# A change to a kernel

A Trainium2 kernel in raw Bass. Each change is traced through the code before it is run; then its result is given, and at the end why.

## The inputs

From the reference program:

~~~python
D_MODEL = 1024
BATCH = 1
SEQ = 256
DEPTH = 2
GRID_W = 64
CTX_LEN = 256
ROPE_BASE = 10000.0
LN_EPS = 1e-5
DEEPNORM_ALPHA = (2 * DEPTH) ** 0.25
DEEPNORM_BETA = (8 * DEPTH) ** -0.25
N_EVEN = (DEPTH + 1) // 2
N_ODD = DEPTH // 2
H_A = 4
DK_A = D_MODEL // 8
DV_A = D_MODEL // 8
CHUNK_A = 128
RET_EXP_FWD = 5.0
RET_EXP_BWD = 5.5
H_B = 4
DK_B = D_MODEL // 16
DV_B = D_MODEL // 8
GLA_RANK = 16
GLA_TAU = 16.0
CHUNK_B = 64
AB_SPLITS = (H_A * DK_A, H_A * DK_A, H_A * DV_A, H_A * DV_A,
             H_B * DK_B, H_B * DK_B, H_B * DV_B, H_B * DV_B, GLA_RANK, GLA_RANK)
AB_IN = sum(AB_SPLITS)
AB_OUT = H_A * DV_A + H_B * DV_B
H_C = 8
DH_C = D_MODEL // 16
DV_C = 2 * DH_C
Q_BLOCK = 128
C_SPLITS = (H_C * 2 * DH_C, H_C * 2 * DH_C, H_C * DV_C)
C_IN = sum(C_SPLITS)
C_OUT = H_C * DV_C
LAMBDA_STD = 0.1
N_GROUPS = 4
EXPERTS_PER_GROUP = 8
N_EXPERTS = N_GROUPS * EXPERTS_PER_GROUP
TOP_K_EXPERT = 2
D_EXPERT = D_MODEL // 2
MOE_BLOCK = 128
N_ODD_2 = DEPTH // 2
def setup_inputs(seed=0):
    out = dict(first_inputs(seed))
    for name, value in second_inputs(seed + 1).items():
        if name != "x":
            out[name + "_2"] = value
    return out
def setup_inputs(seed=0):
    import zlib
    import numpy as np
    out = dict(_drawn_inputs(seed))
    spreads = {}
    factors = {'ada_b': 7.418,
     'ln1_b': 3.44,
     'ln2_b': 3.356,
     'ab_w_lr_f': 7.678,
     'ab_b_lr_f': 24.279,
     'ab_w_lr_b': 6.684,
     'ab_b_lr_b': 8.0,
     'ab_gn_a': 8.0,
     'ab_gn_b': 8.0,
     'c_lq1': 7.359,
     'c_lk1': 6.981,
     'c_lq2': 8.0,
     'c_lk2': 6.637,
     'c_subln_g': 8.0,
     'moe_b_grp': 8.0,
     'moe_b_rexp': 8.0,
     'ctx_2': 4.907,
     'a_q_ln_g_2': 8.0,
     'a_kv_ln_g_2': 8.0,
     'a_w_uq_2': 2.962,
     'a_w_uk_2': 3.304,
     'a_q_norm_g_2': 8.0,
     'a_k_norm_g_2': 8.0,
     'b_conf_dw_b_2': 8.0,
     'b_conf_ln_g_2': 42.873,
     'b_conf_ln_b_2': 119.047,
     'norm2_g_2': 5.653}
    for name, (base, spread) in spreads.items():
        noise = np.random.default_rng([zlib.crc32(name.encode()), seed]).standard_normal(out[name].shape)
        drawn = base * np.exp(spread * noise) if base else spread * noise
        out[name] = jnp.asarray(drawn.astype(out[name].dtype))
    for name, factor in factors.items():
        out[name] = (out[name] * factor).astype(out[name].dtype)
    return out
~~~

## The kernel

This version passes the check below. Parts that the changes do not touch are left out, as marked.

~~~python
from contextlib import ExitStack
import itertools
import math
import numpy as np
import concourse.bass as bass
from concourse import mybir
from concourse.alu_op_type import AluOpType as ALU
F32 = mybir.dt.float32
BF16 = mybir.dt.bfloat16
I32 = mybir.dt.int32
U32 = mybir.dt.uint32
ACT = mybir.ActivationFunctionType
AX_X = mybir.AxisListType.X
P = 128
# ... lines 15 to 21 left out
AB_SUMS, C_SUMS, PICK = 14336, 12288, 22528
KT = D // P
SEQ = 256
T = 2 * SEQ
# ... lines 26 to 35 left out
S = 64
# ... lines 37 to 86 left out
def misc_tables():
    j, i = np.arange(P)[:, None], np.arange(P)[None, :]
    return np.concatenate([np.eye(P), (j < i) * 1.0, np.ones((P, P)), np.tile(np.arange(P), (P, 1)),
# ... lines 90 to 101 left out
    def at(self, k):
        return self.base + k
# ... lines 104 to 111 left out
class Program:
    def __init__(self, nc, ctx, I, out):
        self.nc, self.I, self.out = nc, I, out
# ... lines 115 to 121 left out
        self.bank = [ctx.enter_context(nc.psum_tensor(f"bank{i}", [P, 512], F32)) for i in range(8)]
# ... lines 123 to 126 left out
        self.misc = sb("misc", 5 * P)
# ... lines 128 to 132 left out
        self.ident = self.misc[:, 0:P]
        self.before = self.misc[:, P:2 * P]
        self.ones = self.misc[:, 2 * P:3 * P]
        self.iota = self.misc[:, 3 * P:4 * P]
        self.mean_of = self.misc[:, 4 * P:5 * P]
# ... lines 138 to 144 left out
        self.dve_chain = count("dve_chain")
# ... lines 146 to 191 left out
        while len(self.place) < min(upto, len(self.W)) and self.released:
            s, sem, value = self.released.pop(0)
            self.place.append((s, self.slot_loads[s], sem, value))
            self.slot_loads[s] += 1
    def slot(self, i):
        self.assign(i + 1)
        _, k, n = self.W[i]
        s = self.place[i][0]
        return self.ring[:, s * SLOT:s * SLOT + k * n].rearrange("p (k n) -> p k n", k=k)
    def feed(self, sp, most=None):
        self.assign(len(self.W))
        upto = len(self.place) if most is None else min(len(self.place), self.sent + most)
        while self.sent < upto:
            i = self.sent
            s, _, sem, value = self.place[i]
            if sem is not None:
                sp.wait_ge(sem, value)
            sp.dma_start(self.slot(i), self.W[i][0]).then_inc(self.loaded[s], 16)
            self.sent += 1
    def arrived(self, pe, i):
# ... lines 212 to 217 stand in the diff
        for dst, src in pairs:
            pool.dma_start(dst, src, allow_slow_non_contiguous=True).then_inc(self.params_in.up(16), 16)
    def A(self, off, n):
        assert off + n <= ARENA, (off, n)
        return self.arena[:, off:off + n]
    def st_linear(self, lhsT, chunks, dest):
        nc = self.nc
        groups = []
        for ci, (ns, tiles, _) in enumerate(chunks):
            for n, m in enumerate(tiles):
                groups.append((ci, m, 4 * (ci % 2) + n, len(groups) % 2 == 0))
        def out_of(g):
            c = self.act_done if groups[g][3] else self.dve_done
            return c.sem, c.at(sum(x[3] == groups[g][3] for x in groups[:g + 1]))
        with self.stage() as block:
            @block.tensor
            def _(pe):
                g0 = 0
                for ci, (ns, tiles, ncols) in enumerate(chunks):
                    kts = sum(self.W[self.used + j][1] for j in range(ns))
                    kt = 0
                    for j in range(ns):
                        self.arrived(pe, self.used)
                        sl, kk = self.slot(self.used), self.W[self.used][1]
                        for n, m in enumerate(tiles):
# ... lines 243 to 246 left out
                            for k in range(kk):
                                mm = nc.tensor.matmul(self.bank[bank][:, 0:ncols], lhsT(m, kt + k), sl[:, k, 0:ncols],
# ... lines 249 to 311 left out
    def st_linear_hosting(self, lhsT, chunks, dest, rounds, sums, on_pe=(), lead=0, unmix=None, tables=None, beside=None):
# ... lines 313 to 316 left out
        after, at = [], 0
# ... lines 318 to 334 left out
        with self.stage() as block:
            @block.tensor
            def _(pe):
# ... lines 338 to 356 left out
                def add_up(n):
# ... lines 358 to 360 left out
                    for v in range(vecs[n]):
                        ones = self.ones[:, 0:32] if vecs[n] == 1 else self.A(PICK + 16 * (1 - v), 32)
                        for j in range(4):
                            mm = nc.tensor.matmul(self.bank[6 + n % 2][32 * j:32 * j + 32, :], ones, total(n, v)[:, 512 * j:512 * j + 512],
# ... lines 365 to 484 left out
    def st_transpose(self, src, nt, put, prep=None, nb=KT, bw=P, scale=1.0):
# ... lines 486 to 489 left out
        with self.stage() as block:
            def taken(eng, n):
                eng.wait_ge(self.pe_done.sem, self.pe_done.at(n + 1))
                t, g, k = groups[n]
                return put(t, g), dims(self.bank[n][0:bw, :], [P, k], [1, P])
            @block.vector
            def _(dve):
                link = self.linker(dve, self.dve_chain)
                if prep:
                    self.mod_here(dve)
                    for t in range(nt):
                        prep(link, t).then_inc(self.dve_done.up(), 1)
                for n in range(1, len(groups), 2):
                    dst, bank = taken(dve, n)
                    nc.vector.tensor_scalar(dst, bank, scale, None, ALU.mult)
            @block.scalar
            def _(act):
                for n in range(0, len(groups), 2):
                    dst, bank = taken(act, n)
                    nc.scalar.activation(dst, bank, ACT.Copy, scale=scale)
            @block.tensor
# ... lines 511 to 516 stand in the diff
                        mm = nc.tensor.transpose(self.bank[n][0:bw, q * P:(q + 1) * P],
                                                 src(t)[:, k * bw:(k + 1) * bw], self.ident)
                    mm.then_inc(self.pe_done.up(), 1)
    def put_mixed(self, t, half):
        return dims(self.actT[:, 4 * half * T + 64 * t:], [T, 4], [SEQ, 2], [1, 64])
    def put_pure(self, t, half):
        return dims(self.actT[:, 4 * half * T + P * t:], [T, 4], [1, P])
    def put_for_mixed(self, t, half):
        return dims(self.actT[:, 4 * half * T + (t % 2) * SEQ + 64 * (t // 2):], [T, 4], [P, 2], [1, 64])
    def x_tile(self, t):
        return self.xres[:, t * D:(t + 1) * D]
    def mod_row(self, i):
        return self.mod[:, i * D:(i + 1) * D]
    def modulated(self, dst, i_shift):
        nc = self.nc
        def prep(link, t):
            link(nc.vector.scalar_tensor_tensor(dst(t), self.mod_row(i_shift + 1), 1.0, self.x_tile(t), ALU.add, ALU.mult))
            return nc.vector.tensor_tensor(dst(t), dst(t), self.mod_row(i_shift), ALU.add)
        return prep
    def rstd(self, pool, n, waits):
        pool.wait_ge(self.dve_done.sem, waits)
# ... lines 538 to 570 left out
        self.nc.gpsimd.tensor_tensor(self.stat[:, s:s + 1], self.stat[:, s:s + 1], self.pw[:, 0:1], ALU.pow).then_inc(self.pool_done.up(), 1)
    def mean_at(self, i):
        return self.stat[:, 64 + 2 * i:65 + 2 * i]
    def st_start(self):
        nc, I = self.nc, self.I
        vecs = [I["c"], I["c_ctx"], I["c_2"], I["c_ctx_2"]]
        WIDE, RAW = 20480, 21504
        vec_in, bias_in, x_in = (self.sem[n] for n in ("vec_in", "bias_in", "x_in"))
        with self.stage() as block:
            @block.tensor
            def _(pe):
                pe.wait_ge(vec_in.sem, vec_in.at(80))
                nc.tensor.transpose(self.bank[7][:, 0:32], self.arena[0:32, RAW:RAW + P], self.ident[0:32, 0:32]).then_inc(self.pe_done.up(), 1)
                pe.wait_ge(self.dve_done.sem, self.dve_done.at(1))
                for k in range(KT):
                    self.arrived(pe, self.used)
                    sl = self.slot(self.used)
                    for n in range(4):
                        mm = nc.tensor.matmul(self.bank[n][:, :], self.arena[:, WIDE + k * P:WIDE + (k + 1) * P],
                                              sl[:, 0, 512 * n:512 * n + 512], start=(k == 0), stop=(k == KT - 1))
                    c = self.pe_done if k == KT - 1 else self.weights_used
# ... lines 592 to 597 stand in the diff
            @block.gpsimd
            def _(pool):
                nc.gpsimd.memset(self.pw[:, :], -0.5)
            @block.scalar
            def _(act):
                for v, src in enumerate(vecs):
                    act.dma_start(self.arena[8 * v:8 * v + 8, RAW:RAW + P],
                                  bass.AP(tensor=src.tensor, offset=src.offset, ap=[[P, KT], [1, P]])).then_inc(vec_in.up(16), 16)
                act.dma_start(self.misc[:, :], I["k_misc"]).then_inc(vec_in.up(16), 16)
                act.dma_start(self.mod[:, 0:2048], rows_to_all(I["ada_b"][0][0:2048], 2048)).then_inc(bias_in.up(16), 16)
                for s, n in enumerate(("x", "ctx")):
                    act.dma_start(self.xres[64 * s:64 * s + 64, :].rearrange("p (t d) -> p t d", t=4),
                                  I[n][0].rearrange("(t p) d -> p t d", p=64)).then_inc(x_in.up(16), 16)
                act.wait_ge(self.pe_done.sem, self.pe_done.at(1))
                nc.scalar.activation(self.cols[:, 0:32], self.bank[7][:, 0:32], ACT.Silu).then_inc(self.act_done.up(), 1)
            @block.vector
            def _(dve):
                dve.wait_ge(self.act_done.sem, self.act_done.at(1))
                for v in range(2):
                    ins = nc.vector.tensor_copy(dims(self.arena[:, WIDE + 64 * v:], [P, KT], [1, 64]),
# ... lines 618 to 639 left out
    def mixer_ab(self):
        nc, I, A, bank, actT, mod, stat, sm = self.nc, self.I, self.A, self.bank, self.actT, self.mod, self.stat, self.sem
        O, VA, G, LA, VB, LRT, QBT, QAT, TMP, GT = 0, 4096, 6144, 10240, 12288, 14336, 14848, 16896, 20992, 23040
        QKB, ROPE, BLR, WLR, GN = LA, 4096, 4608, 5120, 3072
        QD, KD, KTT, KTOK = (QAT, TMP), (QAT + 1024, TMP + 1024), (QAT + 2048, VA), (QAT + 3072, VA + 1024)
# ... lines 645 to 649 left out
        S_, at, up = self.signals(*names)
# ... lines 651 to 682 left out
        with self.stage() as block:
            @block.tensor
            def _(pe):
                def turn_o(n, t, half, b):
                    for q in range(4):
                        mm = nc.tensor.transpose(bank[b][:, q * P:(q + 1) * P], A(O + t * D + half * 512 + q * P, P), self.ident)
# ... lines 689 to 717 left out
                def turn_keys(p):
                    for d in range(2):
# ... lines 720 to 722 left out
                        for t in range(4):
                            mm = nc.tensor.transpose(bank[turn_bank[p][d]][:, t * P:(t + 1) * P], A(KTT[p] + d * T + t * P, P), self.ident)
# ... lines 725 to 773 left out
                for t in range(4):
                    for q in range(4):
                        mm = nc.tensor.transpose(bank[3 + t][:, q * P:(q + 1) * P], A(QKB + t * 512 + q * P, P), self.ident)
# ... lines 777 to 801 left out
                score(3)
                mix(2)
                pe.wait_ge(*at("la_ready", 1))
                for b in range(3):
                    sums(0, b)
                mix(3)
                for b in (3, 4):
                    sums(0, b)
                turn_keys(0)
                make_states(0)
                make_att(0)
                for b in range(4):
                    pe.wait_ge(*at("att_ready", (1, 3, 2, 4)[b]))
                    sums(1, b)
                pe.wait_ge(*at("chain_done", 1))
                for h in range(2):
                    for t in range(4):
                        attend(0, h, t, bank[4 + h][:, t * P:(t + 1) * P], t == 0)
                for t in range(4):
                    add_states(0, t, lambda h: bank[4 + h][:, t * P:(t + 1) * P], "c_made" if t == 3 else None, True)
                sums(1, 4)
                turn_keys(1)
                make_states(1)
# ... lines 825 to 830 stand in the diff
                        attend(1, h, t, combined(t, h), True)
                for t in last:
                    add_states(1, t, lambda h: combined(t, h), "c_made", False)
                for n, t in enumerate(last):
                    pe.wait_ge(*at("tile_ready", n + 1))
                    for g in range(2):
                        for q in range(4):
                            mm = nc.tensor.transpose(bank[2 * n + g][:, q * P:(q + 1) * P], group(t, 4 * g + q), self.ident)
                        mm.then_inc(*up("tile_turned"))
            @block.sync
            def _(sp):
                self.feed(sp)
                sp.wait_ge(self.pool_done.sem, self.pool_done.at(1))
                sp.dma_start(self.made[NE * S:MADE, :].rearrange("(p r) (h d) -> p (r h) d", p=P, h=2),
                             dims(self.scx[:, 512:1024], [0, 2 * OVB * S // P], [1, 512])).then_inc(self.cleared, 16)
            @block.gpsimd
            def _(pool):
                nc.gpsimd.memset(self.scx[:, 512:1024], 0.0).then_inc(self.pool_done.up(), 1)
                pool.wait_ge(*at("lr_done", 1))
                self.load_params(pool, [(actT[:, GN:GN + 512], rows_to_all(I["ab_gn_a"][0], 512)),
                                        (actT[:, GN + 512:GN + D], rows_to_all(I["ab_gn_b"][0], 512))])
                def power(k, free):
                    pool.wait_ge(*at("power_in", k + 1))
                    nc.gpsimd.tensor_tensor(dims(stat[:, free[0]:], *free[1]), dims(stat[:, free[0]:], *free[1]), dims(self.pw[:, 0:], *free[1]),
                                            ALU.pow).then_inc(self.pool_done.up(), 1)
                power(0, (0, ([8, 4], [1, 4])))
                power(1, (4, ([8, 4], [1, 2])))
# ... lines 858 to 920 left out
            def _(dve):
# ... lines 922 to 932 left out
                def apply_decay(p):
                    qt, kt = QBT + p * T, QBT + 2 * T + p * T
                    for n in range(6):
                        dve.wait_ge(*at("exp_out", 8 * p + n + 1))
                        d, what = n // 3, n % 3
                        to, of = ((QD[p], qt), (KD[p], kt), (KTT[p], kt))[what]
                        V_.scalar_tensor_tensor(A(to + d * T, T), A(KTOK[p] + 512 * (n % 2), 512), 0.125 if what == 0 else 1.0,
# ... lines 940 to 1052 left out
    def moe(self, layer, nt):
        nc, I, A = self.nc, self.I, self.A
# ... lines 1055 to 1064 left out
        X, bank, sm, stat = AX_X, self.bank, self.sem, self.stat
# ... lines 1066 to 1070 left out
        with self.stage() as block:
            @block.tensor
            def _(pe):
# ... lines 1074 to 1086 left out
                def turn(t):
                    pe.wait_ge(z_ready.sem, z_ready.at(t + 1))
                    if t:
                        pe.wait_ge(zT_ready.sem, zT_ready.at(t))
                    for g in range(2):
                        for q in range(4):
                            k = 4 * g + q
                            mm = nc.tensor.transpose(bank[4 + g][:, q * P:(q + 1) * P], z_t(t)[:, k * P:(k + 1) * P], self.ident)
                        mm.then_inc(z_turned.up(), 1)
                def route(t):
                    pe.wait_ge(zT_ready.sem, zT_ready.at(t + 1))
                    for k in range(KT):
                        mm = nc.tensor.matmul(bank[6][:, 64 * t:64 * t + 36], tok(t, k), A(WR + 36 * k, 36), start=(k == 0), stop=(k == KT - 1))
                    return mm
                project(0)
                pe.wait_ge(self.params_in.sem, self.params_in.at(96))
                for t in range(1, nt):
                    project(t)
                    turn(t - 1)
                    route(t - 1)
# ... lines 1107 to 1118 stand in the diff
                    self.load_mod(sp, 1, 0, 2, (0, 1))
                first_pair = self.pair_sources(layer, 0, NE // 2)
                for n in range(2):
                    src, k, _ = first_pair[R + 2 + n]
                    sp.dma_start(A(OVW + n * SLOT, SLOT).rearrange("p (k n) -> p k n", k=k), src).then_inc(self.spare_in[layer][2 + n], 16)
                self.feed(sp)
                sp.wait_ge(self.cleared, 16)
            @block.gpsimd
            def _(pool):
                wr = A(WR, 288).rearrange("p (k n) -> p k n", k=KT)
                self.load_params(pool, [
                    (A(G1, D), rows_to_all(I["ln1_g"][layer], D)), (A(B1, D), rows_to_all(I["ln1_b"][layer], D)),
                    (wr[:, :, 0:NG], I["moe_w_grp"][layer].rearrange("(k p) n -> p k n", p=P)),
                    (wr[:, :, NG:36], I["moe_w_rexp"][layer].rearrange("(k p) n -> p k n", p=P)),
                    (A(BL, NG), rows_to_all(I["moe_b_grp"][layer], NG)), (A(BL + NG, NE), rows_to_all(I["moe_b_rexp"][layer], NE))])
                for t in range(nt):
                    self.power(pool, t, stat_ready.sem, stat_ready.at(t + 1))
            @block.scalar
            def _(act):
                def take_turned(t):
# ... lines 1139 to 1261 left out
    def experts(self, layer, nt, part, at):
        nc, A, bank, sc = self.nc, self.A, self.bank, self.ex[layer]
        YS, RS, PK, XS, SG, HH, HT, _ = MOE_BUFFERS
# ... lines 1265 to 1272 left out
        earlier = [self.place[start + m][1] for m in range(R)]
# ... lines 1274 to 1276 left out
        both = [self.ring[:, first_of(m) * SLOT:(max(home[m], home[m + 1]) + 1) * SLOT] for m in (0, 2, 4)] + [
            self.actT[:, 0:2 * SLOT], A(OVW, 2 * SLOT), A(0, 2 * SLOT)]
# ... lines 1279 to 1283 left out
        with self.stage() as block:
            @block.tensor
            def _(pe):
# ... lines 1287 to 1300 left out
                def pair(p, first, arrived):
# ... lines 1302 to 1315 left out
                    for f in range(4):
                        mm = nc.tensor.transpose(bank[0][:, f * P:(f + 1) * P], A(HH + f * P, P), self.ident)
                    mm.then_inc(sc["turned"], 1)
                    pe.wait_ge(sc["hT"], p + (first + 1))
                    pe.wait_ge(sc["made"], p + (first + 1))
                    for j in range(2):
                        arrived(p, 8 + 2 * j)
                        arrived(p, 9 + 2 * j)
                        for half in range(2):
                            for f in range(2):
                                for q in range(4):
                                    mm = nc.tensor.matmul(bank[4 + half][Q * q:Q * q + Q, :], A(HT + P * (2 * j + f) + Q * q, Q),
                                                          weights(4 + j, own, q, f * D + half * 512, 512), start=(j == 0 and f == 0),
                                                          stop=(j == 1 and f == 1))
                        mm.then_inc(sc["used"], 1)
                pe.wait_ge(sc["picked"], 1)
                gather_pair()
                pe.wait_ge(sc["split"], 1)
                with pe.Fori(0, PAIRS) as p:
                    pair(p, 0, main_arrived)
                pe.wait_ge(sc["tables"], 1)
                there = blocks(pe)
# ... lines 1338 to 1343 stand in the diff
                def load_main(m, source):
                    src, k, n = source
                    sp.dma_start(view(m, k), src).then_inc(self.loaded[home[m]] if m < R else self.spare_in[layer][m - R], 16)
                assert self.sent == len(self.place) == start + R and R == 6 and not self.released
                first = self.pair_sources(layer, 0, NE // 2)
                for m in (R, R + 1, R + 4, R + 5):
                    load_main(m, first[m])
                sp.wait_ge(sc["split"], 1)
                with sp.Fori(0, PAIRS - 1) as p:
                    a, b = [sp.value_load(A(off, NE // 2)[0:1, bass.ds(p + 1, 1)].bitcast(I32), min_val=0, max_val=NE - 1) for off in (EA, EB)]
                    later = self.pair_sources(layer, a, b)
                    for m in range(2 * R):
                        if m % 2 == 0:
                            sp.wait_ge(sc["used"], p * 6 + (m // 2 + 1))
                        load_main(m, later[m])
                self.sent = self.used = start + 2 * R * PAIRS
                self.place += [None] * (2 * R * PAIRS - R)
                for m in range(R):
                    self.slot_loads[home[m]] = earlier[m] + PAIRS
                    self.released.append((home[m], None, 0))
                sp.wait_ge(sc["tables"], 1)
# ... lines 1365 to 1552 left out
        I, A = self.I, self.A
# ... lines 1554 to 1584 left out
    def st_rows(self, layer, nt, IDX, C1):
        nc, I, A, bank, stat, sm = self.nc, self.I, self.A, self.bank, self.stat, self.sem
        row = lambda r, t: self.fetched(nt, r, t)
        stat_ready, z_ready, z_turned, x_normed, row_scaled = (sm[n] for n in ("stat_ready", "z_ready", "z_turned", "x_normed", "row_scaled"))
        turns = list(range(4)) if layer == 0 else [2, 3, 0, 1]
        put = self.put_mixed if layer == 0 else self.put_pure
        source = lambda t: A(CTX[t - 2], D) if layer and t >= 2 else row(0, t)
        to = lambda n, g: bank[2 * n + g if layer == 0 else (0, 2, 6, 0)[n] + g]
        with self.stage() as block:
            @block.gpsimd
            def _(pool):
                for t in range(2, nt):
                    self.fetch(pool, nt, IDX, t)
                if layer:
                    self.load_params(pool, [
                        (A(MLA_GAIN, 384), rows_to_all(I["a_q_ln_g_2"][0], 384)), (A(MLA_GAIN + 384, 256), rows_to_all(I["a_kv_ln_g_2"][0], 256)),
                        (A(MLA_GAIN + 640, 96), rows_to_all(I["a_q_norm_g_2"][0], 96)), (A(MLA_GAIN + 736, 96), rows_to_all(I["a_k_norm_g_2"][0], 96)),
                        (A(MLA_ROPE, 128).rearrange("p (t n) -> p t n", t=2), I["k_rope_m"].rearrange("(t p) n -> p t n", p=P)),
                        (A(MLA_DFT, 1024), I["k_dft_tok"]), (A(MLA_DFT + 1024, 256), I["k_dft_ch"])])
                for t in range(nt):
                    self.power(pool, t, stat_ready.sem, stat_ready.at(t + 1))
                if layer:
                    for t in range(nt):
                        self.power(pool, 4 + t, x_normed.sem, x_normed.at(t + 1))
# ... lines 1609 to 1618 stand in the diff
                        for q in range(4):
                            k = 4 * g + q
                            mm = nc.tensor.transpose(to(n, g)[:, q * P:(q + 1) * P], source(t)[:, k * P:(k + 1) * P], self.ident)
                        mm.then_inc(z_turned.up(), 1)
            @block.scalar
            def _(act):
                if layer == 0:
                    for t in range(nt):
                        act.wait_ge(self.rows_in[t], 32)
                        nc.scalar.activation(row(0, t), row(0, t), ACT.Copy, scale=A(C1 + t, 1)).then_inc(row_scaled.up(), 1)
                for n, t in enumerate(turns):
                    for g in range(2):
                        act.wait_ge(z_turned.sem, z_turned.at(2 * n + g + 1))
                        nc.scalar.activation(put(t, g), dims(to(n, g)[:, :], [P, 4], [1, P]), ACT.Copy).then_inc(sm["zT_ready"].up(), 1)
            @block.sync
            def _(sp):
                if layer:
                    self.feed(sp, 2)
                for t in range(nt):
                    sp.wait_ge(self.rows_in[t], 32 * (layer + 1))
# ... lines 1639 to 1683 left out
    def overflow_tables(self, link, nt):
# ... lines 1685 to 1700 left out
        link(V_.tensor_tensor_scan(A(CUM, NE), self.ones[:, 0:NE], A(NB, NE), 0.0, ALU.mult, ALU.add))
# ... lines 1702 to 1722 left out
    def st_attention(self, n, ncomp, operands, value, scale, dv, out_at, P0, lam=None, gain=None):
        nc, A, sm, bank, stat = self.nc, self.A, self.sem, self.bank, self.stat
# ... lines 1725 to 1731 left out
        source = (lambda i: mixed(i)) if ncomp == 2 else (lambda i: prob(i, 0))
        with self.stage() as block:
            @block.tensor
            def _(pe):
                def scores(i):
                    if i >= 2:
                        pe.wait_ge(exp_done.sem, exp_done.at(i - 1))
                    for c in range(ncomp):
# ... lines 1740 to 1742 left out
                def turn(i):
                    pe.wait_ge(mix_done.sem, mix_done.at(i + 1))
                    if i >= 2:
                        pe.wait_ge(aT_ready.sem, aT_ready.at(i - 1))
                    for j in range(4):
                        mm = nc.tensor.transpose(bank[4 + i % 2][:, j * P:(j + 1) * P], source(i)[:, j * P:(j + 1) * P], self.ident)
                    mm.then_inc(turned.up(), 1)
                def values(i):
                    pe.wait_ge(aT_ready.sem, aT_ready.at(i + 1))
                    if i >= 2:
                        pe.wait_ge(o_out.sem, o_out.at(i - 1))
                    for j in range(4):
                        mm = nc.tensor.matmul(bank[6 + i % 2][:, 0:dv], aT(i)[:, j * P:(j + 1) * P], value(i, j),
                                              start=(j == 0), stop=(j == 3))
                    mm.then_inc(o_done.up(), 1)
                scores(0)
                scores(1)
                for i in range(n):
                    if i + 2 < n:
                        scores(i + 2)
# ... lines 1763 to 1769 stand in the diff
                def maxima(i):
                    dve.wait_ge(score_done.sem, score_done.at(i + 1))
                    if i >= 2:
                        dve.wait_ge(exp_done.sem, exp_done.at(i - 1))
                    for c in range(ncomp):
                        ins = nc.vector.tensor_reduce(small(i, MAX + c), bank[2 * (i % 2) + c][:, :], AX_X, ALU.max, negate=True)
                    link(ins)
                    nc.vector.tensor_scalar(dims(small(i, MAX), [1, ncomp]), dims(small(i, MAX), [1, ncomp]), scale, None,
                                            ALU.mult).then_inc(max_done.up(), 1)
                def mix(i):
                    dve.wait_ge(exp_done.sem, exp_done.at(i + 1))
                    if i >= 2:
                        dve.wait_ge(turned.sem, turned.at(i - 1))
                        dve.wait_ge(o_out.sem, o_out.at(i - 1))
                    rec = nc.vector.reciprocal(dims(small(i, REC), [1, ncomp]), dims(small(i, SUM), [1, ncomp]))
                    if ncomp == 1:
                        rec.then_inc(mix_done.up(), 1)
                        return
                    link(rec)
                    link(nc.vector.tensor_tensor(small(i, LAMREC), small(i, REC + 1), lam(i), ALU.mult))
# ... lines 1790 to 1836 left out
            def _(act):
                def exps(i):
# ... lines 1839 to 1842 left out
                    for c in range(ncomp):
# ... lines 1844 to 1851 left out
                def take_out(i):
                    act.wait_ge(o_done.sem, o_done.at(i + 1))
                    nc.scalar.activation(out_at(i), bank[6 + i % 2][:, 0:dv], ACT.Copy,
                                         scale=1.0 if ncomp == 2 else small(i, REC)).then_inc(o_out.up(), 1)
# ... lines 1856 to 1863 left out
    def mixer_c(self):
        nc, I, A = self.nc, self.I, self.A
        QR, K, V, QT, KTT, O, XX = 0, 2048, 6144, 10240, 12288, 16384, 18432
# ... lines 1867 to 1909 left out
    def mixer_mla(self):
        nc, I, A, bank, actT, stat, sm = self.nc, self.I, self.A, self.bank, self.actT, self.stat, self.sem
        CQ, KV, UF, CQT, CKT, QM, KM, VM = 0, 768, 1920, 2944, 3712, 4736, 6272, 9344
        QT, KTT, FT, O, ROPED = 11392, 13440, 17536, 19584, 21120
# ... lines 1914 to 1920 left out
        S_, at, up = self.signals(*names)
# ... lines 1922 to 1924 left out
        with self.stage() as block:
            @block.tensor
            def _(pe):
# ... lines 1928 to 1936 left out
                def project(name, tiles, to, ncols):
                    halves = weights(2)
                    for t in tiles:
                        for k in range(KT):
                            mm = nc.tensor.matmul(to(t)[:, 0:ncols], actT[:, k * T + t * P:k * T + t * P + P], halves[k // 4][:, k % 4, :],
# ... lines 1942 to 1944 left out
                def expand(name, lhsT, kt, tiles, to, ncols, wait):
                    w, = weights(1)
                    for t in tiles:
                        wait(t)
                        for k in range(kt):
                            mm = nc.tensor.matmul(to(t)[:, 0:ncols], lhsT(t, k), w[:, k, :], start=(k == 0), stop=(k == kt - 1))
# ... lines 1951 to 1960 left out
                for t in range(2):
                    pe.wait_ge(*at("cq_ready", t + 1))
                    for q in range(3):
                        mm = nc.tensor.transpose(bank[t][:, q * P:(q + 1) * P], A(CQ + 384 * t + q * P, P), self.ident)
                    mm.then_inc(*up("c_turned"))
                for t in range(4):
                    pe.wait_ge(*at("kv_ready", t + 1))
                    for q in range(2):
                        mm = nc.tensor.transpose(bank[2 + t][:, q * P:(q + 1) * P], A(KV + 288 * t + q * P, P), self.ident)
# ... lines 1970 to 1990 left out
                for n in range(12):
# ... lines 1992 to 1994 left out
                    to = bank[2 + n % 4] if n < 4 or n >= 8 else bank[four[n - 4]]
                    for q in range(4):
                        mm = nc.tensor.transpose(to[rows, q * P:(q + 1) * P], A(src + 768 * t + 96 * (4 * g + q), 96), self.ident)
# ... lines 1998 to 2011 left out
            def _(act):
# ... lines 2013 to 2015 left out
                for n in range(6):
                    act.wait_ge(*at("c_turned", n + 1))
                    to, k = (dims(A(CQT + n * P, 1), [SEQ, 3], [1, P]), 3) if n < 2 else (dims(A(CKT + (n - 2) * P, 1), [T, 2], [1, P]), 2)
                    nc.scalar.activation(to, dims(bank[n][:, :], [P, k], [1, P]), ACT.Copy).then_inc(*up("c_taken"))
# ... lines 2020 to 2035 left out
                for n in range(12):
                    act.wait_ge(*at("heads_turned", n + 1))
                    t, g = (n // 2, n % 2) if n < 4 else ((n - 4) // 2, n % 2)
                    to = dims(self.arena[rows, QT + 4 * g * SEQ + t * P:], [SEQ, 4], [1, P]) if n < 4 else \
                        dims(self.arena[rows, KTT + 4 * g * T + t * P:], [T, 4], [1, P])
                    nc.scalar.activation(to, dims((bank[2 + n % 4] if n < 4 or n >= 8 else bank[four[n - 4]])[rows, :], [P, 4], [1, P]),
# ... lines 2042 to 2125 left out
        S_, at, up = self.signals("turned", "taken")
        acc = lambda t, c: bank[2 + 2 * t + c]
        turn_to = lambda t, h: bank[(6, 7, 0, 1)[2 * t + h]]
        with self.stage() as block:
            @block.tensor
            def _(pe):
                for t in range(2):
                    for q in range(4):
                        mm = nc.tensor.transpose(bank[t][:, q * P:(q + 1) * P], A(O + 512 * t + q * P, P), self.ident)
                    mm.then_inc(*up("turned"))
                first = self.used
                for n in range(4):
                    self.arrived(pe, first + n)
                half = lambda c, j: self.slot(first + 2 * c + j)
                for j in (1, 0):
                    for t in range(2):
                        if j == 0:
                            pe.wait_ge(*at("taken", t + 1))
                        for c in range(2):
                            for k in range(4):
                                mm = nc.tensor.matmul(acc(t, c)[:, :], actT[:, (4 * j + k) * T + t * P:(4 * j + k) * T + t * P + P], half(c, j)[:, k, :],
                                                      start=(j == 1 and k == 0), stop=(j == 0 and k == 3))
                            if j == 0:
                                mm.then_inc(sm["proj_done"].up(), 1)
# ... lines 2150 to 2157 stand in the diff
                self.feed(sp)
            @block.gpsimd
            def _(pool):
                self.entry_gain(pool, I["norm2_g_2"][0])
                self.entry_power(pool)
            @block.scalar
            def _(act):
                for t in range(2):
                    act.wait_ge(*at("turned", t + 1))
                    nc.scalar.activation(self.put_pure(t, 0), dims(bank[t][:, :], [P, 4], [1, P]), ACT.Copy).then_inc(*up("taken"))
                for t in range(2):
                    self.entry_take(act, t, turn_to)
            @block.vector
            def _(dve):
                link = self.linker(dve, self.dve_chain)
                self.entry_begin(dve, link, 3)
                for t in range(2):
                    self.entry_sum(dve, link, t, acc, 2)
                    self.entry_z(dve, t, 3)
    def entry_gain(self, pool, row):
# ... lines 2178 to 2210 left out
    def entry_turn(self, pe, t, turn_to):
        sm = self.sem
        for h in range(2):
            pe.wait_ge(sm["z_ready"].sem, sm["z_ready"].at(2 * t + h + 1))
            for q in range(4):
                mm = self.nc.tensor.transpose(turn_to(t, h)[:, q * P:(q + 1) * P], self.A(ENTRY_Z + t * D + 512 * h + q * P, P), self.ident)
# ... lines 2217 to 2241 left out
        I, H = self.I, 256
# ... lines 2243 to 2249 left out
    def ffn(self, l, then_row):
        nc, I, A, bank, sm = self.nc, self.I, self.A, self.bank, self.sem
# ... lines 2252 to 2256 left out
        with self.stage() as block:
            @block.tensor
            def _(pe):
# ... lines 2260 to 2283 left out
                    def part(t, half, f):
                        return nc.tensor.matmul(acc(t, half)[:, :], A(H + 512 * (j % 2) + f * SEQ + t * P, P), w[:, f, half * 512:(half + 1) * 512],
                                                start=(j == 0 and f == 0), stop=(j == n - 1 and f == 1))
                    if j < n - 1:
                        for f in range(2):
                            for t in range(2):
                                for half in range(2):
                                    mm = part(t, half, f)
                        mm.then_inc(down_done.up(), 1)
                        self.frees(self.used, down_done)
                    else:
                        for t in range(2):
                            for half in range(2):
                                part(t, half, 0)
                                part(t, half, 1).then_inc(sm["proj_done"].up(), 1)
                        self.frees(self.used, sm["proj_done"])
                    self.used += 1
                gateup(0)
                for j in range(n):
                    if j + 1 < n:
# ... lines 2304 to 2311 stand in the diff
                self.feed(sp)
                if then_row is None:
                    for t in range(2):
                        for c in range(2):
                            sp.wait_ge(sm["x_taken"].sem, sm["x_taken"].at(2 * t + c + 1))
                            sp.dma_start(self.out[0][t * P:(t + 1) * P, 512 * c:512 * c + 512],
                                         self.x_tile(t)[:, 512 * c:512 * c + 512]).then_inc(sm["stored"].up(16), 16)
                    sp.wait_ge(sm["stored"].sem, sm["stored"].at(64))
            @block.gpsimd
            def _(pool):
                if then_row is not None:
                    self.entry_gain(pool, then_row)
                    self.entry_power(pool)
            @block.scalar
            def _(act):
                for j in range(n):
                    act.wait_ge(gateup_done.sem, gateup_done.at(j + 1))
                    if j >= 2:
                        act.wait_ge(h_ready.sem, h_ready.at(j - 1))
                    nc.scalar.activation(A(SG + 512 * (j % 2), 512), bank[2 - 2 * (j % 2)][:, :], ACT.Silu).then_inc(silu_done.up(), 1)
                if then_row is not None:
# ... lines 2333 to 2357 left out
    def mixer_conv(self):
        nc, I, A, bank, actT, sm = self.nc, self.I, self.A, self.bank, self.actT, self.sem
        U, CB, SB_, CV, XC, SQ, RW, PC, SC, VR = 2048, 7168, 8400, 9600, 10624, 11648, 12672, 13200, 14000, 15100
        CW, SW, TAPS = 288, 260, 31
        names = ("in_done", "in_taken", "taps_turned", "taps_in", "cv_ready", "mean_done", "sq_ready", "var_done", "var_in", "rs_done", "xc_ready",
                 "silu_done", "short_done")
        S_, at, up = self.signals(*names)
# ... lines 2365 to 2371 left out
        with self.stage() as block:
            @block.tensor
            def _(pe):
                def average(of, b, to, name):
                    nc.tensor.matmul(bank[to][:, :], self.mean_of, two(of, b), start=True, stop=True).then_inc(*up(name))
                for j in range(10):
                    if j == 2:
                        pe.wait_ge(self.params_in.sem, self.params_in.at(80))
                        for c in range(4):
                            mm = nc.tensor.transpose(bank[6][:, 64 * c:64 * c + 37], self.arena[0:37, RW + c * P:RW + (c + 1) * P], self.ident[0:37, 0:37])
                        mm.then_inc(*up("taps_turned"))
                    if j >= 6:
                        pe.wait_ge(*at("in_taken", j - 5))
# ... lines 2385 to 2395 left out
                    if j == 6:
                        pe.wait_ge(*at("cv_ready", 1))
                        average(CV, 0, 6, "mean_done")
                    if j == 7:
                        pe.wait_ge(*at("sq_ready", 1))
                        average(SQ, 0, 7, "var_done")
                pe.wait_ge(*at("cv_ready", 2))
                average(CV, 1, 6, "mean_done")
                first = self.used
                for n in range(4):
                    self.arrived(pe, first + n)
                w = lambda c, k: self.slot(first + 2 * c + k // 4)[:, k % 4, :]
                def products(ks, t, c):
                    for k in ks:
                        mm = nc.tensor.matmul(acc(t, c)[:, :], lhsT(k, t), w(c, k), start=(k == 0), stop=(k == 3))
                    return mm
                def for_all(ks):
                    for t in range(2):
                        for c in range(2):
                            products(ks, t, c)
# ... lines 2416 to 2421 stand in the diff
                pe.wait_ge(*at("short_done", 1))
                for_all((4, 5))
                pe.wait_ge(*at("short_done", 2))
                for_all((6, 7))
                pe.wait_ge(*at("silu_done", 2))
                for t in range(2):
                    for c in range(2):
                        products((2, 3), t, c).then_inc(sm["proj_done"].up(), 1)
                for n in range(4):
# ... lines 2431 to 2438 stand in the diff
                self.load_mod(sp, 3, 2, 6, (0,))
                self.feed(sp)
            @block.gpsimd
            def _(pool):
                at_row, pairs = 0, []
                for name, k in rows:
                    src = I[name][0] if k > 1 else I[name]
                    pairs.append((self.arena[at_row:at_row + k, RW:RW + 512], src))
                    at_row += k
                self.load_params(pool, pairs)
                pool.wait_ge(self.params_in.sem, self.params_in.at(80))
                self.entry_gain(pool, I["norm2_g_2"][1])
                self.entry_power(pool)
            @block.scalar
            def _(act):
                def take(j):
                    act.wait_ge(*at("in_done", j + 1))
                    nc.scalar.activation(A(U + 512 * j, 512), bank[j % 6][:, :], ACT.Sigmoid if j in (2, 3) else ACT.Copy).then_inc(*up("in_taken"))
                def root(b):
                    act.wait_ge(*at("var_in", b + 1))
# ... lines 2459 to 2475 left out
            def _(dve):
# ... lines 2477 to 2483 left out
                def taps(b, between):
                    dve.wait_ge(*at("in_taken", 3 + b))
# ... lines 2486 to 2513 left out
                def short(b):
                    dve.wait_ge(*at("in_taken", 9 + b))
# ... lines 2516 to 2535 left out
        I = self.I
# ... lines 2537 to 2571 left out
    I = {n: nc.dram_tensor(n, a.shape, mybir.dt.from_np(a.dtype), kind="ExternalInput").ap() for n, a in arrays.items()}
# ... lines 2573 to 2576 left out
~~~

## The check

Each version is built for the chip and then run in the instruction-level simulator with its race detector on. The run must end, and the outputs must be finite and agree with the reference within bounds. A version can fail by a data race, a semaphore race, a deadlock, NaN or inf, wrong values, a read of memory that it has not written, or a refusal by the build. The simulator fills memory that was never written with NaN and refuses most reads of bytes that still belong to an earlier tile.

## Change 1, to the kernel above

~~~diff
--- before.py
+++ after.py
@@ -212,6 +212,9 @@
         self.assign(i + 1)
         s, earlier, _, _ = self.place[i]
         pe.wait_ge(self.loaded[s], 16 * (earlier + 1))
+    def keep_warm(self, to, n, ncols=512):
+        for _ in range(n):
+            self.nc.tensor.matmul(to[:, 0:ncols], self.ones, self.misc[:, 0:ncols], start=True, stop=True)
     def frees(self, w, c):
         self.released.append((self.place[w][0], c.sem, c.total))
     def load_params(self, pool, pairs):
@@ -511,6 +514,8 @@
             def _(pe):
                 for n, (t, g, blocks) in enumerate(groups):
                     if prep and g == 0:
+                        if 0 < t < nt - 1:
+                            self.keep_warm(self.bank[7], 1, 256)
                         pe.wait_ge(self.dve_done.sem, self.dve_done.at(t + 1))
                     for q in range(blocks):
                         k = 4 * g + q
@@ -592,6 +597,7 @@
                     mm.then_inc(c.up(), 1)
                     self.frees(self.used, c)
                     self.used += 1
+                self.keep_warm(self.bank[7], 4)
             @block.sync
             def _(sp):
                 self.feed(sp)
@@ -825,6 +831,8 @@
                 make_att(1)
                 for h in range(4):
                     pe.wait_ge(*at("att_ready", 5 + h))
+                    if h == 0:
+                        self.keep_warm(bank[0], 3)
                 pe.wait_ge(*at("chain_done", 2))
                 for t in last:
                     for h in range(2):
@@ -1107,12 +1115,16 @@
                 for n in range(4):
                     self.frees(first + n, proj_done)
                 self.used += 4
+                self.keep_warm(bank[0], 2)
                 turn(nt - 1)
+                self.keep_warm(bank[0], 1)
                 route(nt - 1).then_inc(logits_done.up(), 1)
+                self.keep_warm(bank[0], 4)
                 pe.wait_ge(m_ready.sem, m_ready.at(1))
                 nc.tensor.matmul(bank[7][:, 0:NE * (nt + 1)], self.before, A(M, NE * (nt + 1)), start=True, stop=False)
                 nc.tensor.matmul(bank[7][:, 0:NE * (nt + 1)], self.ones, A(TMP + 128, NE * (nt + 1)), start=False,
                                  stop=True).then_inc(counted.up(), 1)
+                self.keep_warm(bank[0], 2)
             @block.sync
             def _(sp):
                 if layer == 0:
@@ -1338,6 +1350,7 @@
                 with pe.Fori(0, NOV) as q:
                     with pe.If(there > 2 * q):
                         pair(q, PAIRS, over_arrived)
+                self.keep_warm(bank[1], 4)
             @block.sync
             def _(sp):
                 view = lambda m, k: slot(m).rearrange("p (k n) -> p k n", k=k)
@@ -1609,10 +1622,14 @@
             @block.tensor
             def _(pe):
                 for n, t in enumerate(turns):
+                    if layer == 0 and n in (1, 2):
+                        self.keep_warm(bank[7], 2 * n)
                     if layer and n == 2:
+                        self.keep_warm(bank[6], 3)
                         for c in (2, 3):
                             pe.wait_ge(sm["zT_ready"].sem, sm["zT_ready"].at(2 * c - 2))
                             self.key_latent(pe, self.used, c)
+                        self.keep_warm(bank[6], 5)
                     if t < nt:
                         pe.wait_ge(z_ready.sem, z_ready.at(t + 1))
                     for g in range(2):
@@ -1763,7 +1780,10 @@
                     turn(i)
                     if i >= 1:
                         values(i - 1)
+                    if i >= n - 2:
+                        self.keep_warm(bank[1], 1)
                 values(n - 1)
+                self.keep_warm(bank[1], 2 * ncomp - 1)
             @block.vector
             def _(dve):
                 link = self.linker(dve, self.dve_chain)
@@ -2150,8 +2170,10 @@
                 for n in range(4):
                     self.frees(first + n, sm["proj_done"])
                 self.used += 4
+                self.keep_warm(bank[1], 2)
                 self.entry_turn(pe, 0, turn_to)
                 self.first_gateup(pe, 0)
+                self.keep_warm(bank[1], 1, 256)
                 self.entry_turn(pe, 1, turn_to)
             @block.sync
             def _(sp):
@@ -2304,8 +2326,10 @@
                         gateup(j + 1)
                     down(j)
                 if then_row is not None:
+                    self.keep_warm(bank[3], 2)
                     self.entry_turn(pe, 0, turn_to)
                     self.first_in(pe, 0)
+                    self.keep_warm(bank[3], 1, 256)
                     self.entry_turn(pe, 1, turn_to)
             @block.sync
             def _(sp):
@@ -2416,6 +2440,8 @@
                 pe.wait_ge(*at("in_taken", 8))
                 pe.wait_ge(*at("silu_done", 1))
                 for_all((0, 1))
+                pe.wait_ge(*at("in_taken", 9))
+                self.keep_warm(bank[2], 4)
                 pe.wait_ge(*at("sq_ready", 2))
                 pe.wait_ge(*at("var_in", 1))
                 average(SQ, 1, 7, "var_done")
@@ -2431,8 +2457,10 @@
                     self.frees(first + n, sm["proj_done"])
                 self.used += 4
                 pe.wait_ge(*at("in_taken", 10))
+                self.keep_warm(bank[7], 2)
                 self.entry_turn(pe, 0, turn_to)
                 self.first_gateup(pe, 0)
+                self.keep_warm(bank[7], 1, 256)
                 self.entry_turn(pe, 1, turn_to)
             @block.sync
             def _(sp):
~~~

### Trace

1. Hunks in order.
- `keep_warm`: new helper. It issues n matmuls, stationary `self.ones` (misc columns 256..383), moving `misc[:, 0:ncols]`, start and stop both True, with no semaphore.
- `st_transpose`: one matmul on bank 7, 256 columns, for 0 < t < nt-1.
- `st_start`: four on bank 7, at the end of PE.
- `mixer_ab`: three on bank 0, after `att_ready` 5.
- `moe`: 2, 1, 4 and 2 on bank 0.
- `experts`: four on bank 1, after both loops.
- `st_rows`: 2 and 4 on bank 7 (layer 0); 3 and 5 on bank 6 (layer 1).
- `st_attention`: bank 1 for i >= n-2, then 2*ncomp-1 more.
- MLA output: bank 1, twice.
- `ffn`: bank 3, twice.
- `mixer_conv`: new wait `in_taken` 9 and bank 2; then bank 7, twice.

2. Operands. `self.misc = sb("misc", 5 * P)` gives 640 columns, so 0:512 is inside. Each output lies in a bank tensor of [128, 512] F32, exactly one 2 KiB bank. Who writes misc first? In `st_start` ACT loads it with a `vec_in` increment. The four vectors and misc make 5 * 16 = 80, and PE waits `vec_in.at(80)` before anything else. Written and ordered.

3. What a dummy matmul can destroy. The Trainium skill's PSUM page says a first matmul clears the written-bits of its whole 2 KiB bank in the quadrants it writes, and that a PE write beside another engine's access to the same bank and quadrant collides. So the target bank must hold no open group and no active reader, even at 256 columns, and no unread result in the columns that the dummy writes. PE against itself is in order for these dummies, which take all 128 rows and so have no second row tile in their mode: the TensorE page says matmuls start and complete in program order.

4. `st_transpose`. Group n uses `self.bank[n]`. With nt = 4 and two groups a tile, t = 1 starts at n = 2, t = 2 at n = 4, and bank 7 belongs to t = 3, g = 1. Its reader waits `pe_done.at(8)`, after the real transposes. The dummies at t = 1 and 2 come before those. With nt = 2 no t qualifies. Clean.

5. `st_start`. Bank 7 columns 0:32 are read by the Silu, which increments `act_done`. DVE opens with `dve.wait_ge(self.act_done.sem, self.act_done.at(1))`, and PE waits `dve_done.at(1)` before its k loop. The dummies follow the loop, so that read is over. Banks 0..3 hold the real sums and are untouched. The later DVE lines are left out.

6. `mixer_ab`. Is bank 0 free once `att_ready` reaches 5? For pair 0, `pe.wait_ge(*at("att_ready", (1, 3, 2, 4)[b]))` precedes `sums(1, b)`. This fits the first attention block occupying the bank of b = 0. Under the same mapping, count 5 releases bank 0 for pair 1, and the dummy sits right behind that wait. The bodies of `make_att`, `make_states` and `combined` are left out, so this mapping is an inference. Later writes (attend, add_states, final transposes to `bank[2 * n + g]`) follow in PE order.

7. `moe`. Turns use banks 4 and 5, routing bank 6, counts bank 7, leaving 0..3 for `project`. With two banks a tile in alternation, nt = 4 puts tile 2 in banks 0,1 and tile 3 in 2,3. The last loop trip runs `turn(2)`, which waits `z_ready.at(3)`, and z of tile 2 derives from its projection. So bank 0 has been read before the first dummy. With nt = 2, `turn(0)` waits `z_ready.at(1)`, which covers tile 0. The open group on bank 7 (`before`, then `ones`) has no dummy between its two matmuls, and the dummies use bank 0. The body of `project` is left out, so the alternation is inferred.

8. `experts`. Visible PE targets are bank 0 (turned h) and banks 4,5 (outputs). Gather and gate/up targets are left out. Could a gather for a pair that never runs still be read in bank 1 at the end? The printed lines name no bank-1 user, so this stays open as a modest risk. The dummy adds no wait and no count to the loops.

9. `st_rows`. Layer 0: n = 1 writes banks 2,3 and n = 2 writes 4,5; bank 7 is only used at n = 3, g = 1, later. Layer 1: `(0, 2, 6, 0)[n] + g` gives 0,1 then 2,3 then 6,7 then 0,1. The dummies on bank 6 precede the n = 2 transposes that overwrite it. Could `key_latent` have put a result in bank 6 just before the five dummies? The n = 2 transposes write 6,7 directly afterwards with only a `z_ready` wait possible, so no surviving latent could sit there; tiles also take 0..3, which points to 4,5. Closed.

10. `st_attention`. Scores of i are in `bank[2 * (i % 2) + c]`. For ncomp = 2, bank 1 holds component 1 of even i. If n is even, say 16, at i = 14 the last scores in bank 1 are those of 14. `turn(14)` waited `mix_done.at(15)`; mix(14) waited `exp_done.at(15)`; and exps needs the maxima. Both readers are done. At i = 15 the scores are in banks 2,3. An odd n would fail, since scores(n-1) would sit in bank 1 unread. The call sites are left out, but eight heads (H_C = 8) times whole query tiles is even. For ncomp = 1 scores use banks 0 and 2 only. The final dummies come after all of that.

11. MLA output. Bank 1 held the transposes of t = 1; ACT copied them and incremented `taken`, and PE waited `at("taken", 2)` in the j == 0 pass. acc is banks 2..5. `turn_to` is 6,7 for t = 0 and 0,1 for t = 1. Does `first_gateup` use bank 1 before the second dummy? `ffn` reads gate j from `bank[2 - 2 * (j % 2)]`, so j = 0 lives at bank 2 and its pair most likely at 3. The second dummy precedes `entry_turn(1)`. Closed as far as printed.

12. `ffn`. Bank 3 is most likely the up half of even j. `down(j)` consumes h, which was computed from it, so the readers are over after the last down. The second dummy follows `first_in(pe, 0)`. A bank-3 turn of tile 0 would be safe only if `first_in` waits for ACT to take it, which it must do to use that tile's transposed data. `first_in` writing bank 3 itself would be a fault, but its lines are left out.

13. `mixer_conv`, new wait. Inputs go to `bank[j % 6]`: 6→0, 7→1, 8→2, 9→3. Bank 2 last held j = 8, released by `in_taken` 9, exactly the wait added. The older `in_taken` 8 wait frees 0, 1, 4, 5 for the sums, so bank 2 is not an accumulator under that reading. Can the wait deadlock? The matmuls of j = 8 were issued earlier. A cycle needs ACT to place take(8) behind root(1), whose `var_in` 2 depends on the later `average(SQ, 1, 7, ...)`. ACT's order is left out. `short(0)` needs the same count. Nothing printed forms a cycle.

14. `mixer_conv`, bank 7. The second variance there was consumed before `silu_done` 2, which PE waited for. After `entry_turn(0)`, `first_gateup(pe, 0)` needs all of tile 0 transposed, so even a bank-7 turn has been copied out before the last dummy.

15. Weighing. Dummies add no increments, so no count moves; one wait is new. Every target with visible users is idle by a named wait or is first used later in its stage; one wait aside, nothing else on PE changes. The riskiest new access is bank 0 in `mixer_ab`, resting on `att_ready` 5; next come bank 1 in `experts` and the position of take(8) on ACT. If one fails, a PSUM race is the likely form. The forecast is a pass.

Verdict before the run: it passes the check (chance of passing: 77 in 100).

### Result

The version passed the check. It also gave the right result on a Trainium2 chip.

## Why change 1 passed

A near version failed with a data race:

~~~text
PsumBankConflict: PSUM bank conflict (core 0): DVE READ(bank5) and the earlier PE WRITE(bank5) both use PSUM bank 5, partitions 0-31, and nothing orders them: the earlier instruction is PE instruction #715 and engine DVE is only synchronized with PE instructions through #699.
Prior Instruction I-1466 :  PE Matmult out=[dt.float32@bank5_set+128:[[512, 128], [1, 128]]] in=[dt.float32@misc_set:[[640, 128], [1, 128]], dt.float32@misc_set+256:[[640, 128], [1, 128]]] start_tensor_calc=True stop_tensor_calc=True tile_size=(128, 128) tile_position=(0, 0) 
[cut]
~~~

From that version to this one:

~~~diff
--- before.py
+++ after.py
@@ -830,8 +830,8 @@
                 make_states(1)
                 make_att(1)
-                for _ in range(16):
-                    nc.tensor.matmul(bank[5][:, P:2 * P], self.ones, self.ident, start=True, stop=True)
                 for h in range(4):
                     pe.wait_ge(*at("att_ready", 5 + h))
+                    if h == 0:
+                        self.keep_warm(bank[0], 3)
                 pe.wait_ge(*at("chain_done", 2))
                 for t in last:
@@ -840,6 +840,4 @@
                 for t in last:
                     add_states(1, t, lambda h: combined(t, h), "c_made", False)
-                for _ in range(10):
-                    nc.tensor.matmul(bank[5][:, P:2 * P], self.ones, self.ident, start=True, stop=True)
                 for n, t in enumerate(last):
                     pe.wait_ge(*at("tile_ready", n + 1))
~~~

The easiest place to break was `mixer_ab`, in the second pair's attention, where DVE still reads PSUM banks while PE would otherwise idle. The three dummies go to `bank[0]`, and they stand under `if h == 0:` directly behind `pe.wait_ge(*at("att_ready", 5 + h))`, so PE has seen count 5 before it writes. That count likely reports that the scores in bank 0 were consumed; the body of `make_att` is not printed.

The near version wrote `bank[5][:, P:2 * P]` with `self.ones` and `self.ident`, once in sixteen matmuls before the `att_ready` loop and once in ten after `add_states`. The message names such a matmul: output `bank5_set+128`, inputs `misc_set` and `misc_set+256`, PE instruction #715. DVE read bank 5 while synchronized with PE only through #699. The distance is 16, which likely points to the block of sixteen; the message does not say which block.

The rule is from the message and the PSUM page: a PE write and another engine's access to the same bank and quadrant must be ordered, whatever the columns. The dummies carry no increment, so a DVE read in the same stage that follows them is ordered only if it waits, directly or through another engine, on a later PE increment. The new target and position avoid the unordered read of bank 5.

The trace in hindsight. The forecast was right. The step that decided it is step 6, which ties bank 0 to `att_ready` 5; it marks the bank mapping as an inference, because `make_att` and `combined` are left out. Steps 7, 8, 11, 12, 13 and 14 also rest on left-out lines: `project`, the gather banks, `first_gateup`, `first_in` and ACT's order in `mixer_conv`. Step 10 rests on unprinted call sites for an even n. The pass settles these doubts for the simulator: no conflict on bank 1 in `experts`, and no cycle through `in_taken` 9. The chip run gave the right result too. Recounted: 5 * 16 = 80, misc holds 640 columns, and `bank[2 * (i % 2) + c]` gives banks 0 and 1 for i = 14.

To carry over. When filler matmuls without an increment are added to keep PE busy, check for each target bank that it holds no open group and no unread result in the filler's columns, that every earlier reader on another engine in the same stage is behind a wait PE has passed, and that every later reader in that stage waits, directly or through another engine, on the increment of a PE matmul, transpose or drain after the filler; disjoint columns of the bank do not help against another engine's access.
